# A change to a kernel

A Trainium2 kernel in raw Bass. Each change is traced through the code before it is run; then its result is given, and at the end why.

## The inputs

From the reference program:

~~~python
D_MODEL = 1024
BATCH = 1
SEQ = 256
DEPTH = 1
N_HEADS = 8
HEAD_DIM = 64
ATTN_WIDTH = N_HEADS * HEAD_DIM
ROPE_THETA = 10000.0
MOBA_BLOCK = 256
MOBA_TOPK = 3
Q_CHUNK = 64
SSM_GROUP_SIZE = 16
SSM_GROUPS = 32
SSM_WIDTH = SSM_GROUPS * SSM_GROUP_SIZE
SSM_STATE = 64
DT_MIN = 0.001
DT_MAX = 0.1
IN_WIDTH = SSM_WIDTH + 3 * ATTN_WIDTH + 2 * D_MODEL
N_EXPERTS = 32
TOP_K = 4
D_FF = D_MODEL
SWIGLU_ALPHA = 1.702
SWIGLU_LIMIT = 7.0
MOE_BLOCK = 128
NORM_EPS = 1e-6
NEG_INF = -1e30
DEPTH_2 = 2
NEG_INF_2 = -1e30
TINY = 1e-30
D_FF_2 = 2816
Q_BLOCK = 128
MLA_HEADS = 8
MLA_NOPE = 64
MLA_ROPE = 32
MLA_V = 64
MLA_Q_LORA = 256
MLA_KV_LORA = 128
GLA_HEADS = 4
GLA_DK = 64
GLA_DV = 128
GLA_GATE_RANK = 16
GLA_GATE_TAU = 16.0
GLA_CHUNK = 64
NSA_HEADS = 16
NSA_KV_GROUPS = 4
NSA_HEAD_DIM = 64
NSA_CMP_LEN = 32
NSA_CMP_STRIDE = 16
NSA_CMP_HIDDEN = 128
NSA_SEL_LEN = 64
NSA_TOP_N = 16
NSA_WINDOW = 512
NSA_Q_BLOCK = 64
NSA_FORCE_SCORE = 1e4
HY_IN = sum(HY_SPLITS)
def setup_inputs(seed=0):
    out = dict(first_inputs(seed))
    for name, value in second_inputs(seed + 1).items():
        if name != "x":
            out[name + "_2"] = value
    return out
def setup_inputs(seed=0):
    import zlib
    import numpy as np
    out = dict(_drawn_inputs(seed))
    spreads = {}
    factors = {'ffn_post_g': 3.179,
     'ssm_lam_re': 200.0,
     'b_gate': 8.0,
     'b_up': 8.0,
     'b_down': 8.0,
     'ffn_norm_2': 3.745,
     'mix_norm_2': 3.271,
     'mla_q_norm_2': 8.0,
     'mla_kv_norm_2': 8.0,
     'gla_b_a_2': 3.35,
     'gla_out_norm_2': 7.688,
     'nsa_pos_k_2': 21.42,
     'final_norm_2': 22.846,
     'nsa_pos_v_2': 23.142,
     'ssm_c_re': 4.657}
    for name, (base, spread) in spreads.items():
        noise = np.random.default_rng([zlib.crc32(name.encode()), seed]).standard_normal(out[name].shape)
        drawn = base * np.exp(spread * noise) if base else spread * noise
        out[name] = jnp.asarray(drawn.astype(out[name].dtype))
    for name, factor in factors.items():
        out[name] = (out[name] * factor).astype(out[name].dtype)
    return out
~~~

## The kernel

This version passes the check below. Parts that the changes do not touch are left out, as marked.

~~~python
from contextlib import ExitStack
import numpy as np
import concourse.bass as bass
from concourse import mybir
F32 = mybir.dt.float32
F32R = mybir.dt.float32r
BF16 = mybir.dt.bfloat16
I32 = mybir.dt.int32
ALU = mybir.AluOpType
ACT = mybir.ActivationFunctionType
AX_X = mybir.AxisListType.X
P = 128
S = 256
TT = S // P
D = 1024
KT = D // P
# ... lines 17 to 19 left out
E = 32
# ... lines 21 to 23 left out
STEP_COLS = 256
STEP_TILES = STEP_COLS // P
STEP_GATE = KT * STEP_COLS
STEP_WIDTH = 2 * STEP_GATE + STEP_TILES * D
MOE_SLOTS = 64
# ... lines 29 to 39 left out
PIECE = STEP_GATE
FFN_STEPS = DFF2 // STEP_COLS
# ... lines 42 to 47 left out
HEADS, HD = 8, 64
MLA_H, MLA_NOPE, MLA_ROPE, MLA_V = 8, 64, 32, 64
MLA_QK = MLA_NOPE + MLA_ROPE
Q_LORA, KV_LORA = 256, 128
GLA_H, GLA_DK, GLA_DV, GLA_RANK, GLA_TAU, CHUNK = 4, 64, 128, 16, 16.0, 64
NCH = S // CHUNK
NSA_H, NSA_G = 16, 4
CMP_LEN, CMP_STRIDE, CMP_HID = 32, 16, 128
N_CMP = (S - CMP_LEN) // CMP_STRIDE + 1
# ... lines 57 to 76 left out
    at, out = 0, {}
# ... lines 78 to 84 left out
ADA_GROUP = 2048
ADA_PARTS = ((0, 1, 2), (3, 4, 5), (6, 7))
ADA_TAIL = 2 * ADA_GROUP + 2 * 512
HYA = Q_LORA + KV_LORA + MLA_ROPE + GLA_RANK
# ... lines 89 to 117 left out
        self.src, self.width, self.slot, self.free, self.landed = src, width, slot, free, landed
class Batch:
    def __init__(self, q, k, v, out, first=True, last=True, gate=None, cmp=None):
        self.q, self.k, self.v, self.out, self.first, self.last, self.gate, self.cmp = q, k, v, out, first, last, gate, cmp
        self.n = self.pair = self.first_n = self.first_pair = None
def plan_ring(sig):
    freed = [None] * 3
    landed = [0] * 3
    plan, order = {}, []
    turn = 0
    def item(name, src, width, done, slot=None):
        nonlocal turn
        if slot is None:
            slot = turn % 3
            turn += 1
        landed[slot] += 16
        plan[name] = Item(src, width, slot, freed[slot], landed[slot])
        order.append(plan[name])
        freed[slot] = done
# ... lines 137 to 158 left out
    before = list(order)
# ... lines 160 to 162 left out
    def ffn(q):
        base = FFN_STEPS * q
        for m in range(FFN_STEPS):
            item(f"ffn{q}_{m}", ("ffn", q * FFN_STEPS + m), SLOT, (sig["ffn_down_lo"], base + m + 1))
    ffn(0)
    for j in range(4):
# ... lines 169 to 182 stand in the diff
    lo, hi = PARAM_AT[name]
    return k["params"][:, lo + (a or 0):(lo + b if b is not None else hi)]
def con(k, name, a=None, b=None):
    lo, hi = CONST_AT[name]
    return k["consts"][:, lo + (a or 0):(lo + b if b is not None else hi)]
# ... lines 188 to 209 left out
def ada_tensor(k, pe, j):
    s = k["sig"]
    g, part = divmod(j, 3)
# ... lines 213 to 215 left out
    for kk, kt in enumerate(ADA_PARTS[part]):
# ... lines 217 to 220 left out
def ada_vector(k, dve, g):
# ... lines 222 to 224 left out
    bias, gain = (k["ring"][it.slot][:, 2 * ADA_GROUP + i * 512:2 * ADA_GROUP + (i + 1) * 512] for i in range(2))
# ... lines 226 to 241 left out
        mm = pe.matmul(k["ps"][6][:, 4 * c:4 * c + 4], k["ada_r"][:, 0, c * P:(c + 1) * P], con(k, "ident")[:, 0:P:32], start=True, stop=True)
# ... lines 243 to 248 left out
    at = 4 * (kt % 4) + kt // 4
# ... lines 250 to 263 left out
    at = (2 + 2 * g) * D + c * 512
# ... lines 265 to 284 left out
    for part in (PI_HI, PI_MID, PI_LO):
# ... lines 286 to 301 left out
def norm_stats_scalar(k, act, i):
    s = k["sig"]
    for t in range(TT):
        act.wait_ge(s["x_ready"], 2 * i + t + 1)
        act.activation(k["xn"][:, t, :], k["x"][:, t, :], ACT.Square, accum_out=k["ss"][:, t:t + 1]).then_inc(s["sumsq"], 1)
    act.wait_ge(s["meansq"], i + 1)
    act.activation(k["ss"][:, 2:4], k["ss"][:, 2:4], ACT.Sqrt).then_inc(s["root"], 1)
def stream_at(i):
    return 4 + 4 * (i - 2)
# ... lines 311 to 317 stand in the diff
def token_scale_vector(k, dve, i, squared=False):
    s, vs = k["sig"], k["vs"]
    dve.wait_ge(s["sumsq"], 2 * i + 2)
    dve.tensor_scalar(k["ss"][:, 2:4], k["ss"][:, 0:2], 1.0 / D, EPS, ALU.mult, ALU.add).then_inc(s["meansq"], 1)
    dve.wait_ge(s["root"], i + 1)
    if squared:
        vs.mark(dve.reciprocal(k["ss"][:, 4:6], k["ss"][:, 2:4]))
        vs.wait()
        dve.tensor_tensor(k["ss"][:, 6:8], k["ss"][:, 4:6], k["ss"][:, 4:6], ALU.mult).then_inc(s["xn_ready"], 2)
    else:
        dve.reciprocal(k["ss"][:, 4:6], k["ss"][:, 2:4]).then_inc(s["xn_ready"], 2)
def mixer_norm_scalar(k, act, i, gain):
    s = k["sig"]
    for b in range(2):
# ... lines 332 to 338 stand in the diff
    s = k["sig"]
    act.wait_ge(s["gcol_done"], 1)
    for b in range(2):
        act.wait_ge(s["xT_ready"], b + 1)
        for kk in range(2):
            kt = 2 * b + kk
            gain, shift = modulation(k, kt)
            ins = act.activation(k["hT"][:, kt, :], k["ps"][b][:, kk * S:(kk + 1) * S], ACT.Identity, scale=gain, bias=shift)
        ins.then_inc(s["hT_act"], 1)
def first_norm_vector(k, dve):
    s = k["sig"]
    dve.wait_ge(s["gcol_done"], 1)
    for b in range(2, 4):
        dve.wait_ge(s["xT_ready"], b + 1)
        for kk in range(2):
            kt = 2 * b + kk
# ... lines 355 to 382 stand in the diff
    dve.wait_ge(s["sumsq"], 2 * i + 2)
    dve.tensor_scalar(k["ss"][:, 2:4], k["ss"][:, 0:2], 1.0 / D, EPS, ALU.mult, ALU.add).then_inc(s["meansq"], 1)
# ... lines 385 to 387 left out
    for t in range(TT):
        dve.tensor_scalar(k["xn"][:, t, :], k["x"][:, t, :], k["ss"][:, 4 + t:5 + t], None, ALU.mult).then_inc(s["xn_ready"], 1)
def mixer_norm_vector(k, dve, i, gain):
    s = k["sig"]
    for b in range(2, 4):
# ... lines 393 to 416 stand in the diff
    for b in range(4):
        for kk in range(2):
            for t in range(TT):
# ... lines 420 to 428 stand in the diff
        u = base + 2 * j + t
        if kt == 0:
# ... lines 431 to 436 stand in the diff
def project_read(k, eng, t, base, dsts, part=None, banks=(0, 1, 2, 3), norm=None):
    s = k["sig"]
    for j in part or range(len(dsts)):
# ... lines 440 to 444 left out
        if norm is not None:
            eng.wait_ge(s["xn_ready"], 2 * norm + 2)
        scale = k["ss"][:, 4 + t:5 + t] if norm is not None else 1.0
        if t == 0:
            eng.activation(d, bank, ACT.Copy, scale=scale).then_inc(s["proj_act"], 1)
        elif norm is not None:
            eng.tensor_scalar(d, bank, scale, None, ALU.mult).then_inc(s["proj_dve"], 1)
# ... lines 452 to 458 left out
        for ff in range(2):
# ... lines 460 to 564 left out
        at = i * n + q * SSM_Q + jj
# ... lines 566 to 652 left out
        for n_, (c, trig, part) in enumerate(((0, 0, 0), (1, 1, 1), (2, 0, 1), (2, 1, 0))):
# ... lines 654 to 679 left out
        for ff in range(2):
# ... lines 681 to 708 left out
        for src, n, col in pieces:
# ... lines 710 to 719 left out
        src = k["ps"][b % 4][0:n, 0:cols]
# ... lines 721 to 738 left out
    mask, ident = k["mask_b"][:, 0, :], k["mask_b"][:, 1, :]
# ... lines 740 to 742 left out
        banks = [k["ps"][2 * (u.n % 3) + side] for side in range(2)]
# ... lines 744 to 778 left out
def attend_vector(k, dve, batches, scale):
# ... lines 780 to 783 left out
        banks = k["banks"][:, 2 * b:2 * b + 2, :]
# ... lines 785 to 789 left out
    def normalise(u):
# ... lines 791 to 799 left out
        for side in range(2):
            for t, (lo, hi) in enumerate(((0, P), (P, 3 * P))):
                p = k["prob"][:, u.n % 2, side, lo:hi]
                ins = dve.tensor_scalar(p, p, st[:, 3, t, side:side + 1], None, ALU.mult)
# ... lines 804 to 810 left out
def attend_scalar(k, act, batches, scale):
    s = k["sig"]
    def exps(u):
# ... lines 814 to 817 left out
        for side in range(2):
            for t, (lo, hi) in enumerate(((0, P), (P, 3 * P))):
                ins = act.activation(k["prob"][:, u.n % 2, side, lo:hi], k["ps"][2 * (u.n % 3) + side][:, lo:hi], ACT.Exp, bias=st[:, 1, t, side:side + 1], scale=scale,
# ... lines 821 to 858 left out
        g, at = h // (NSA_H // NSA_G), 3 * h
# ... lines 860 to 876 left out
        for ff in range(2):
# ... lines 878 to 897 left out
def merge_vector(k, dve):
    s, vs = k["sig"], k["vs"]
    for u in range(KT):
        dve.wait_ge(s["merge_sig"], u + 1)
        m = k["msig"][:, u % 2, :]
# ... lines 903 to 912 stand in the diff
        for kt in range(KT):
            mm = pe.matmul(bank[:, :], src[:, kt, t * P:(t + 1) * P], k["ring"][it.slot][:, kt * 512:(kt + 1) * 512], start=kt == 0, stop=kt == KT - 1)
        mm.then_inc(s["out_ready"], 1)
def sqrt_table_scalar(k, act):
    act.activation(k["spare"][:, :], k["one_row"][:, 0:1], ACT.Sqrt)
def post_norm_scalar(k, act, sem, sem_at, src, done, base):
    s = k["sig"]
    for u in range(4):
        if sem is not None:
            act.wait_ge(sem, sem_at[u])
        half, t = divmod(u, 2)
        act.activation(k["junk"][:, :], src(half, t), ACT.Square, accum_out=k["ss4"][:, t, half:half + 1]).then_inc(done, 1)
        act.wait_ge(done, u + 1)
    act.wait_ge(s["post_mean"], base + 1)
    act.activation(k["ss"][:, 2:4], k["ss"][:, 2:4], ACT.Sqrt).then_inc(s["post_root"], 1)
def post_norm_vector(k, dve, src, done, base, row):
    s, vs = k["sig"], k["vs"]
    def gained(u):
        half, t = divmod(u, 2)
        dve.wait_ge(done, u + 1)
        g = k["rows"][:, row * D + half * 512:row * D + (half + 1) * 512]
        vs.mark(dve.tensor_tensor(k["xn"][:, t, half * 512:(half + 1) * 512], src(half, t), g, ALU.mult))
# ... lines 935 to 937 left out
    vs.mark(dve.tensor_tensor(k["ss"][:, 0:2], k["ss4"][:, :, 0], k["ss4"][:, :, 1], ALU.add))
    vs.wait()
    dve.tensor_scalar(k["ss"][:, 2:4], k["ss"][:, 0:2], 1.0 / D, EPS, ALU.mult, ALU.add).then_inc(s["post_mean"], 1)
# ... lines 941 to 944 left out
    for t in range(TT):
        dve.scalar_tensor_tensor(out=k["x"][:, t, :], in0=k["xn"][:, t, :], scalar=k["ss"][:, 4 + t:5 + t], in1=k["x"][:, t, :], op0=ALU.mult, op1=ALU.add).then_inc(s["x_ready"], 1)
def moe_norm_scalar(k, act):
    s = k["sig"]
    for t in range(TT):
        act.wait_ge(s["moe_done"], t + 1)
        act.activation(k["junk_row"][:, :], k["total"][:, t, :], ACT.Square, accum_out=k["ss"][:, t:t + 1]).then_inc(s["post_square"], 1)
        act.wait_ge(s["post_square"], t + 1)
    act.wait_ge(s["post_mean"], 2)
    act.activation(k["ss"][:, 2:4], k["ss"][:, 2:4], ACT.Sqrt).then_inc(s["post_root"], 1)
def moe_norm_vector(k, dve):
# ... lines 956 to 958 left out
    vs.mark(dve.tensor_tensor(k["xn"][:, 0, :], k["total"][:, 0, :], g, ALU.mult))
    dve.wait_ge(s["post_square"], 2)
    dve.tensor_scalar(k["ss"][:, 2:4], k["ss"][:, 0:2], 1.0 / D, EPS, ALU.mult, ALU.add).then_inc(s["post_mean"], 1)
    vs.mark(dve.tensor_tensor(k["xn"][:, 1, :], k["total"][:, 1, :], g, ALU.mult))
# ... lines 963 to 972 stand in the diff
        self.first = self.last = None
# ... lines 974 to 984 left out
        self.at = {e.v: e for e in events}
# ... lines 986 to 999 left out
def moe_plan():
    units, events, plan = [], [], []
    for a in range(MOE_SWEEPS):
        new, done = len(units), len(events)
        for p, kind in enumerate(MOE_KINDS):
# ... lines 1005 to 1007 left out
            order = [(u, i) for i in range(2) for u in group if not (u.light and i)]
# ... lines 1009 to 1020 left out
def moe_stream():
    out, last = [], {}
    for a, plan in enumerate(MOE_PLAN):
        for w in plan.slots:
            use = [(e, j) for e in plan.events if e.v == w for parts in e.gate_parts for j in parts]
            use += [(e, j) for e in plan.events if e.down_at == w for j in e.down_parts]
            for e, j in use:
                piece = (a, e.unit.p, j)
# ... lines 1029 to 1047 left out
    at = 16 + 4 * (kt % 4) + kt // 4
    return k["fcol"][:, at:at + 1]
def router_shift(k, kt):
    at = 2 + 4 * (kt % 4) + kt // 4
    return k["fcol"][:, at:at + 1]
def router_weights_scalar(k, act):
# ... lines 1054 to 1058 left out
    for kt in range(KT):
        ins = act.activation(k["wr"][:, kt * E:(kt + 1) * E], k["params"][:, lo + kt * E:lo + (kt + 1) * E], ACT.Copy, scale=router_gain(k, kt))
# ... lines 1061 to 1064 left out
    for kt in range(KT):
        mm = pe.matmul(k["ps"][3][:, 0:E], router_shift(k, kt).to_broadcast([P, P]), k["params"][:, lo + kt * E:lo + (kt + 1) * E], start=kt == 0, stop=kt == KT - 1)
# ... lines 1067 to 1085 left out
        dve.tensor_copy(k["hT"][:, 0:4, t * P:(t + 1) * P], k["ps"][2 * t][:, :].rearrange("p (a b) -> p a b", a=4)).then_inc(s["hT_dve"], 1)
# ... lines 1087 to 1091 left out
    dve.tensor_scalar(k["ss"][:, 2:4], k["ss"][:, 0:2], 1.0 / D, EPS, ALU.mult, ALU.add).then_inc(s["meansq"], 1)
# ... lines 1093 to 1099 left out
    xn = k["xn"][:, t, :]
# ... lines 1101 to 1120 left out
        for kt in range(KT):
# ... lines 1122 to 1126 left out
        mm = pe.matmul(k["ps"][6][:, t * E:(t + 1) * E], k["lgT"][:, t * P:(t + 1) * P], con(k, "fold"), start=True, stop=True)
# ... lines 1128 to 1159 left out
        for half in range(2):
# ... lines 1161 to 1169 left out
        vs.mark(dve.scalar_tensor_tensor(out=lg[:, t, :], in0=k["ps"][6][:, t * E:(t + 1) * E], scalar=k["ss"][:, 4 + t:5 + t], in1=k["router_c"][:, :], op0=ALU.mult, op1=ALU.add))
# ... lines 1171 to 1205 left out
    dve.tensor_copy(k["order"][0:1, :], k["ps"][7][0:1, E:2 * E]).then_inc(s["router_dve"], 1)
# ... lines 1207 to 1217 left out
        ins = dve.tensor_scalar(k["wtok"][:, t, :], k["wtok"][:, t, :], k["stat"][:, 0, 6 + t:7 + t], None, ALU.mult)
# ... lines 1219 to 1249 left out
    for half in range(2):
# ... lines 1251 to 1254 left out
    for half in range(2):
# ... lines 1256 to 1306 left out
        for kt in range(KT):
# ... lines 1308 to 1314 left out
        at = u.n % 2 * MOE_SLOTS
# ... lines 1316 to 1374 left out
        base = moe_back(plan, u, t)
# ... lines 1376 to 1379 left out
        for half in range(2):
# ... lines 1381 to 1416 left out
    base = moe_back(plan, u, t)
# ... lines 1418 to 1422 left out
    for half in range(2):
        total = k["total"][:, t, half * 512:(half + 1) * 512]
        ins = dve.tensor_tensor(total, total, k["ps"][base + half][:, :], ALU.add)
# ... lines 1426 to 1493 left out
def moe_scalar(k, act, sweep):
# ... lines 1495 to 1497 left out
    def gathered(q):
# ... lines 1499 to 1501 left out
        for b in range(2):
            ins = act.activation(k["xeT"][:, q % 2, 4 * b:4 * b + 4, :].rearrange("p a b -> p (a b)"), k["ps"][4 + b][:, :], ACT.Copy)
# ... lines 1504 to 1543 left out
def moe_sync(k, sp, sweep):
# ... lines 1545 to 1548 left out
    for n, (a, p, j) in enumerate(MOE_STREAM):
# ... lines 1550 to 1558 left out
        elif n == 6:
            sp.wait_ge(s["y_init"], 2)
        elif n == 7:
# ... lines 1562 to 1568 stand in the diff
    def gate_up(m, piece):
        n = base + m
# ... lines 1571 to 1582 stand in the diff
                h = [k[part][:, kt, t * P:(t + 1) * P] for part in ("hT_hi", "hT_lo")]
                mm = split_product(pe, k["ps"][2 * (n % 2) + t][:, :], h, w, kt == 0, kt == KT - 1)
# ... lines 1585 to 1588 left out
        for ff in range(STEP_TILES):
# ... lines 1590 to 1592 left out
    def down(m):
# ... lines 1594 to 1599 left out
        def product(ff, t, half):
            acts = [k[part][:, ff, t * P:(t + 1) * P] for part in ("act_hi", "act_lo")]
            at = ff * D + half * 512
# ... lines 1603 to 1613 stand in the diff
                    for half in range(2):
                        mm = product(ff, t, half)
            mm.then_inc(s["down_done"], 1)
# ... lines 1617 to 1627 left out
def ffn_weights_low(k, dve, q, m, piece):
    s = k["sig"]
    n = FFN_STEPS * q + m
    dve.wait_ge(*((s["ffn_down_hi"], n + 1) if piece == 2 else (s["ffn_w_hi"], 2 * n + piece + 1)))
    w = k["ring"][k["plan"][f"ffn{q}_{m}"].slot][:, piece * PIECE:(piece + 1) * PIECE]
    low_part(dve, k["ffn_lo"][:, piece, :], w, k["ffn_hi"][:, piece, :]).then_inc(s["ffn_down_lo"] if piece == 2 else s["ffn_w_lo"], 1)
def ffn_vector(k, dve, q, gain):
    s, vs = k["sig"], k["vs"]
    base = FFN_STEPS * q
    def weights_low(m, piece):
        ffn_weights_low(k, dve, q, m, piece)
    def swiglu(m):
        n = base + m
        banks = [k["ps"][2 * (n % 2) + t] for t in range(TT)]
# ... lines 1642 to 1644 left out
            vs.mark(dve.scalar_tensor_tensor(out=sg, in0=banks[t][:, 0:STEP_COLS], scalar=k["ss"][:, 6 + t:7 + t], in1=sg, op0=ALU.mult, op1=ALU.mult))
        vs.wait()
        for t in range(TT):
            sg = k["sg"][:, t * STEP_COLS:(t + 1) * STEP_COLS]
            ins = dve.tensor_tensor(sg, sg, banks[t][:, STEP_COLS:2 * STEP_COLS], ALU.mult)
        ins.then_inc(s["gu_drained"], 1)
    def turned_low(m):
# ... lines 1652 to 1660 stand in the diff
    weights_low(1, 1)
    for m in range(FFN_STEPS):
        weights_low(m, 2)
        turned_low(m)
        if m + 2 < FFN_STEPS:
            weights_low(m + 2, 0)
        if m + 1 < FFN_STEPS:
# ... lines 1668 to 1676 stand in the diff
def ffn_weights_high(k, act, q, m, piece):
    s = k["sig"]
    n = FFN_STEPS * q + m
    it = k["plan"][f"ffn{q}_{m}"]
    act.wait_ge(k["landed"][it.slot], it.landed)
    if piece == 2:
        act.wait_ge(s["down_done"], downs_at(q, m))
    elif n >= 1:
        act.wait_ge(s["gu_ready"], 2 * (n - 1) + piece + 1)
    act.activation(k["ffn_hi"][:, piece, :], k["ring"][it.slot][:, piece * PIECE:(piece + 1) * PIECE], ACT.Copy).then_inc(s["ffn_down_hi"] if piece == 2 else s["ffn_w_hi"], 1)
def ffn_scalar(k, act, q, gain):
    s = k["sig"]
    base = FFN_STEPS * q
    def weights_high(m, piece):
        ffn_weights_high(k, act, q, m, piece)
    def sigmoid(m):
        n = base + m
        act.wait_ge(s["gu_ready"], 2 * n + 2)
        for t in range(TT):
            ins = act.activation(k["sg"][:, t * STEP_COLS:(t + 1) * STEP_COLS], k["ps"][2 * (n % 2) + t][:, 0:STEP_COLS], ACT.Sigmoid, scale=k["ss"][:, 4 + t:5 + t])
        ins.then_inc(s["sig_ready"], 1)
    def turned_high(m):
        n = base + m
# ... lines 1700 to 1708 stand in the diff
    sigmoid(0)
    weights_high(1, 1)
    for m in range(FFN_STEPS):
        weights_high(m, 2)
        turned_high(m)
        if m + 2 < FFN_STEPS:
            weights_high(m + 2, 0)
        if m + 1 < FFN_STEPS:
# ... lines 1717 to 1722 stand in the diff
        for half in range(2):
            u = 2 * t + half
            act.wait_ge(s["x_ready"], stream_at(8) + u + 1)
# ... lines 1726 to 1728 left out
        act.activation(k["ss"][:, 2 + t:3 + t], k["ss"][:, 2 + t:3 + t], ACT.Sqrt).then_inc(s["root"], 1)
def final_vector(k, dve):
    s, vs = k["sig"], k["vs"]
    dve.wait_ge(s["final_loaded"], 16)
    def gained(u):
        t, half = divmod(u, 2)
        cols = slice(half * 512, (half + 1) * 512)
        dve.wait_ge(s["x_ready"], stream_at(8) + u + 1)
        vs.mark(dve.tensor_tensor(k["xn"][:, t, cols], k["x"][:, t, cols], k["final_row"][:, cols], ALU.mult))
    def mean(t):
        dve.wait_ge(s["sumsq"], 16 + 2 * t + 2)
        vs.mark(dve.tensor_tensor(k["ss"][:, t:t + 1], k["ss4"][:, t, 0:1], k["ss4"][:, t, 1:2], ALU.add))
        vs.wait()
        dve.tensor_scalar(k["ss"][:, 2 + t:3 + t], k["ss"][:, t:t + 1], 1.0 / D, EPS, ALU.mult, ALU.add).then_inc(s["meansq"], 1)
    def finish(t):
# ... lines 1744 to 1746 left out
        dve.tensor_scalar(k["xn"][:, t, :], k["xn"][:, t, :], k["ss"][:, 4 + t:5 + t], None, ALU.mult).then_inc(s["xn_ready"], 1)
# ... lines 1748 to 1754 left out
    gained(2)
    finish(0)
# ... lines 1757 to 1769 stand in the diff
    for t in range(TT):
        act.wait_ge(s["proj_act"], 5)
# ... lines 1772 to 1787 left out
            dve.tensor_scalar(k["lora_n"][:, t, lo:lo + w], k["hya"][:, t, lo:lo + w], k["small"][:, 8 + 2 * c + t:9 + 2 * c + t], None, ALU.mult)\
# ... lines 1789 to 1853 left out
    at = (2 * t + h // 2) * P
# ... lines 1855 to 1859 left out
        mm = pe.matmul(k["ps"][6][:, c * S:(c + 1) * S], k["params"][0:GLA_RANK, wa + c * P:wa + (c + 1) * P], k["gaT"][0:GLA_RANK, :], start=True, stop=True)
# ... lines 1861 to 1902 left out
        vs.mark(dve.tensor_scalar(z[:, c, :], k["ps"][6][:, c * S:(c + 1) * S], k["params"][:, ba + c:ba + c + 1], None, ALU.add))
# ... lines 1904 to 1948 left out
        vs.mark(dve.tensor_tensor(k["hyr"][:, t, :], k["hyr"][:, t, :], k["rsig"][:, t, :], ALU.mult))
# ... lines 1950 to 1983 left out
        kd = k["kd"][:, t, w, :, :, :]
# ... lines 1985 to 2005 left out
        for kt in range(KT):
# ... lines 2007 to 2015 left out
    at = 4096 + 384
# ... lines 2017 to 2019 left out
        mm = pe.matmul(k["ps"][6][0:N_CMP, g * HD:(g + 1) * HD], k["hidT"][:, 0, g * N_CMP:(g + 1) * N_CMP], w[:, at:at + HD], start=True, stop=True)
# ... lines 2021 to 2024 left out
        mm = pe.matmul(k["ps"][7][quad:quad + 32, h // 8 * HD:(h // 8 + 1) * HD], k["hid_v"][:, g, :, :].rearrange("p a b -> p (a b)"), w[:, at + HD:at + 2 * HD], start=True, stop=True)
# ... lines 2026 to 2028 left out
        mm = pe.transpose(k["ps"][4][:, g * N_CMP:(g + 1) * N_CMP], k["kcmp"][0:N_CMP, g, :, :].rearrange("p a b -> p (a b)"), con(k, "ident")[0:N_CMP, 0:N_CMP])
# ... lines 2030 to 2040 left out
    for half in range(2):
# ... lines 2042 to 2078 left out
    add, one = con(k, "cmp_add"), con(k, "cmp_one")
# ... lines 2080 to 2112 left out
        ins = act.activation(k["gates"][:, t, :], k["ps"][6][:, 48 * t:48 * (t + 1)], ACT.Sigmoid, scale=k["ss"][:, 4 + t:5 + t])
# ... lines 2114 to 2120 left out
def program(nc, src, out):
    ctx = ExitStack()
    with ctx:
        def sem(name):
            return ctx.enter_context(nc.semaphore(name))
        k = {"src": src}
        k["sig"] = {n: sem(n) for n in SIGNALS}
# ... lines 2128 to 2130 left out
        k["banks"] = ctx.enter_context(nc.psum_tensor("bank", [P, 8, 512], F32))
        k["ps"] = [k["banks"][:, i, :] for i in range(8)]
        def place(stack, name, shape, dt=F32):
# ... lines 2134 to 2203 left out
        first = dict(k)
# ... lines 2205 to 2243 left out
        ffn = ExitStack()
# ... lines 2245 to 2251 left out
        ffn.close()
        hy = ExitStack()
# ... lines 2254 to 2261 stand in the diff
                            ("ge", [P, 3, 2, S]), ("gdec", [P, 2, NCH]), ("kdecT", [P, 2, S]), ("qintraT", [P, 2, S]), ("qinterT", [P, 2, S]),
                            ("kdec", [P, TT, 2, P]), ("AT", [P, 2, 4, P]), ("state", [P, 2, 3, P])):
# ... lines 2264 to 2267 left out
        for name, shape in (("mk", [P, TT, 768]), ("mqT", [P, MLA_H, S]), ("mkT", [P, MLA_H, S]), ("prob", [P, 2, 2, 3 * P]), ("probT", [P, 2, 2, 3 * P])):
            place2(a, second, name, shape)
        a.close()
# ... lines 2271 to 2277 stand in the diff
        a = ExitStack()
        for name, shape in (("kcvT", [P, 4, S]), ("blk", [P, CMP_LEN, NSA_G, N_CMP]), ("hidT", [P, 2, NSA_G * N_CMP]), ("hid_v", [P, NSA_G, 2, 16]), ("kcr", [P, S]), ("kcmp", [P, NSA_G, 2, HD]),
                            ("kcmpT", [P, NSA_G, N_CMP])):
# ... lines 2281 to 2287 stand in the diff
        block = ctx.enter_context(nc.Block())
        f = first
        gain = {}
# ... lines 2291 to 2296 left out
        moba, mla, nsa = moba_batches(f), mla_batches(second), nsa_batches(third)
# ... lines 2298 to 2329 left out
        def _(act):
# ... lines 2331 to 2383 left out
            end_phase(k, act, 3)
            turn_read(second, act, mla_turn_jobs(second)[1], 12, 0)
# ... lines 2386 to 2393 stand in the diff
            turn_read(third, act, nsa_turn_jobs(third)[1], 20, 0)
            cmp_scalar(third, act)
            end_phase(k, act, 4)
# ... lines 2397 to 2402 stand in the diff
        @block.vector
        def _(dve):
# ... lines 2405 to 2462 left out
            turn_read(second, dve, gla_turn_jobs(second)[1], 10, 1)
            end_phase(k, dve, 3)
# ... lines 2465 to 2477 stand in the diff
            mixer_norm_vector(k, dve, 6, gain["mix", 1])
            project_read(third, dve, 1, 16, [third["nq"][:, :, 0:512], third["nq"][:, :, 512:1024], third["kcv"], third["nkv"], third["nwv"]], norm=6)
            dve.wait_ge(s["proj_dve"], 13)
            nsa_rows(third, dve, k["vs"], 1, s["nsa_dve"], k["tmp_dve"])
            turn_read(third, dve, nsa_turn_jobs(third)[1], 20, 1)
# ... lines 2483 to 2491 stand in the diff
        def _(pe):
            s = k["sig"]
# ... lines 2494 to 2500 left out
            pe.wait_ge(s["hT_act"], 2)
            pe.wait_ge(s["hT_dve"], 2)
# ... lines 2503 to 2509 left out
            attend_tensor(f, pe, moba)
            merge_tensor(f, pe)
# ... lines 2512 to 2526 stand in the diff
            turn_tensor(second, pe, hy_turn_jobs(second)[0], 4)
            turned(k, pe, 10)
# ... lines 2529 to 2536 left out
            pe.wait_ge(s["mla_pool"], 1)
            turn_tensor(second, pe, mla_turn_jobs(second)[0], 12)
# ... lines 2539 to 2551 stand in the diff
            pe.wait_ge(s["proj_dve"], 13)
            turn_tensor(third, pe, nsa_turn_jobs(third)[0], 20)
            turned(k, pe, 30)
            cmp_tensor(third, pe)
            pe.wait_ge(s["cmp_p"], 2)
# ... lines 2557 to 2564 stand in the diff
            s = k["sig"]
            for each in (k, f, second, third):
# ... lines 2567 to 2630 left out
def layout(a):
# ... lines 2632 to 2669 left out
    for g in range(3):
        cols = slice(g * ADA_GROUP, (g + 1) * ADA_GROUP)
        by_kt = by_tile(w["ada_w"][:, cols])
        for part, kts in enumerate(ADA_PARTS):
# ... lines 2674 to 2686 left out
    hy = w["hy_w_in_2"]
# ... lines 2688 to 2705 left out
def kernel(**inputs):
# ... lines 2707 to 2710 left out
    src = {n: nc.dram_tensor(f"in_{n}", v.shape, mybir.dt.from_np(v.dtype), kind="ExternalInput").ap() for n, v in arrays.items()}
# ... lines 2712 to 2715 left out
~~~

## The check

Each version is built for the chip and then run in the instruction-level simulator with its race detector on. The run must end, and the outputs must be finite and agree with the reference within bounds. A version can fail by a data race, a semaphore race, a deadlock, NaN or inf, wrong values, a read of memory that it has not written, or a refusal by the build. The simulator fills memory that was never written with NaN and refuses most reads of bytes that still belong to an earlier tile. The race detector takes semaphore waits and drains, with what follows from them, as order. Queue order serves between TensorE's matmuls and transposes, except in the row-tile case below; on another engine it does not order a compute instruction's write after an earlier compute instruction's read, whatever the distance. It also counts as data races, when nothing orders them, two engines on one PSUM bank and 32-partition quadrant, reads included; two matmuls from different row tiles of one tiling mode into one bank and quadrant; and two Pool instructions in which different Q7 cores both read or both write the same 16 partitions, the cores being counted from each operand's start partition. A wait on an engine's compute instruction covers its earlier compute instructions. Most reads of SBUF or PSUM bytes last written under another tensor's name are refused, padding included.

## Change 1, to the kernel above

~~~diff
--- before.py
+++ after.py
@@ -169,14 +169,14 @@
         item(f"hy{j}", ("hy_in", j), HYA * KT if j == 0 else 4096, (sig["proj_ready"], 8 + 2 * j + 2))
     item("lora", ("lora", 0), 2 * 768 + 1024, (sig["lora_ready"], 8))
     for j in range(2):
-        item(f"hy_out{j}", ("hy_out", j), 4096, (sig["out_ready"], 4 + 3 + j))
+        item(f"hy_out{j}", ("hy_out", j), 4096, (sig["out_ready"], 4 + 2 * j + 2))
     ffn(1)
     ffn(2)
     for j in range(5):
         item(f"nsa{j}", ("nsa_in", j), 4096, (sig["proj_ready"], 16 + 2 * j + 2))
     item("nsa_c", ("nsa_c", 0), 4096 + 384 + 128, (sig["cmp_kv"], 2))
     for j in range(2):
-        item(f"nsa_out{j}", ("nsa_out", j), 4096, (sig["out_ready"], 8 + 3 + j))
+        item(f"nsa_out{j}", ("nsa_out", j), 4096, (sig["out_ready"], 8 + 2 * j + 2))
     ffn(3)
     return plan, before, order
 def par(k, name, a=None, b=None):
@@ -311,7 +311,7 @@
 def stream_squares_scalar(k, act, i):
     s = k["sig"]
     for t in range(TT):
-        act.wait_ge(s["x_ready"], stream_at(i) + 2 * t + 2)
+        act.wait_ge(s["x_ready"], stream_at(i) + 3 + t)
         act.activation(k["xn"][:, t, :], k["x"][:, t, :], ACT.Square, accum_out=k["ss"][:, t:t + 1]).then_inc(s["sumsq"], 1)
     act.wait_ge(s["meansq"], i + 1)
     act.activation(k["ss"][:, 2:4], k["ss"][:, 2:4], ACT.Sqrt).then_inc(s["root"], 1)
@@ -332,7 +332,7 @@
         act.wait_ge(s["xT_ready"], 4 * i + b + 1)
         for kk in range(2):
             kt = 2 * b + kk
-            ins = act.activation(k["hT"][:, kt, :], k["ps"][b][:, kk * S:(kk + 1) * S], ACT.Copy, scale=gain[:, kt:kt + 1])
+            ins = act.activation(k["hT"][:, kt, :], turn_bank(k, b)[:, kk * S:(kk + 1) * S], ACT.Copy, scale=gain[:, kt:kt + 1])
         ins.then_inc(s["hT_act"], 1)
     stream_squares_scalar(k, act, i)
 def first_norm_scalar(k, act):
@@ -355,28 +355,27 @@
             gain, shift = modulation(k, kt)
             ins = dve.tensor_scalar(k["hT"][:, kt, :], k["ps"][b][:, kk * S:(kk + 1) * S], gain, shift, ALU.mult, ALU.add)
         ins.then_inc(s["hT_dve"], 1)
-def turn_bank(k, i, b):
-    first = {4: 2, 7: 2}.get(i, 0)
-    return k["ps"][(first + b) % 4]
-def ffn_norm_scalar(k, act, i, gain):
-    s = k["sig"]
-    for b in range(4):
+def quarters(by_half):
+    return [(t, half) for half in range(2) for t in range(TT)] if by_half else [(t, half) for t in range(TT) for half in range(2)]
+def turn_bank(k, b):
+    return k["ps"][(0, 1, 4, 5)[b]]
+def ffn_norm_scalar(k, act, i, gain, half):
+    s = k["sig"]
+    for b in range(2 * half, 2 * half + 2):
         act.wait_ge(s["xT_ready"], 4 * i + b + 1)
         for kk in range(2):
             kt = 2 * b + kk
-            ins = act.activation(k["hT_hi"][:, kt, :], turn_bank(k, i, b)[:, kk * S:(kk + 1) * S], ACT.Copy, scale=gain[:, kt:kt + 1])
-        if b % 2 == 1:
-            ins.then_inc(s["hT_act"], 1)
-def ffn_norm_vector(k, dve, i, gain):
-    s = k["sig"]
-    for b in range(4):
-        dve.wait_ge(s["hT_act"], 2 * i + b // 2 + 1)
+            ins = act.activation(k["hT_hi"][:, kt, :], turn_bank(k, b)[:, kk * S:(kk + 1) * S], ACT.Copy, scale=gain[:, kt:kt + 1])
+    ins.then_inc(s["hT_act"], 1)
+def ffn_norm_vector(k, dve, i, gain, half):
+    s = k["sig"]
+    dve.wait_ge(s["hT_act"], 2 * i + half + 1)
+    for b in range(2 * half, 2 * half + 2):
         for kk in range(2):
             kt = 2 * b + kk
-            ins = dve.scalar_tensor_tensor(out=k["hT_lo"][:, kt, :], in0=turn_bank(k, i, b)[:, kk * S:(kk + 1) * S], scalar=gain[:, kt:kt + 1],
+            ins = dve.scalar_tensor_tensor(out=k["hT_lo"][:, kt, :], in0=turn_bank(k, b)[:, kk * S:(kk + 1) * S], scalar=gain[:, kt:kt + 1],
                                            in1=k["hT_hi"][:, kt, :].bitcast(F32), op0=ALU.mult, op1=ALU.subtract)
-        if b % 2 == 1:
-            ins.then_inc(s["hT_dve"], 1)
+    ins.then_inc(s["hT_dve"], 1)
 def norm_rows_vector(k, dve, i):
     s = k["sig"]
     vs = k["vs"]
@@ -393,24 +392,18 @@
         dve.wait_ge(s["xT_ready"], 4 * i + b + 1)
         for kk in range(2):
             kt = 2 * b + kk
-            ins = dve.tensor_scalar(k["hT"][:, kt, :], k["ps"][b][:, kk * S:(kk + 1) * S], gain[:, kt:kt + 1], None, ALU.mult)
+            ins = dve.tensor_scalar(k["hT"][:, kt, :], turn_bank(k, b)[:, kk * S:(kk + 1) * S], gain[:, kt:kt + 1], None, ALU.mult)
         ins.then_inc(s["hT_dve"], 1)
     token_scale_vector(k, dve, i)
-def stream_turn_tensor(k, pe, i):
-    s = k["sig"]
-    for b in range(4):
-        if b % 2 == 0:
-            pe.wait_ge(s["x_ready"], stream_at(i) + 3 + b // 2)
+def stream_turn_tensor(k, pe, i, half):
+    s = k["sig"]
+    pe.wait_ge(s["x_ready"], stream_at(i) + 2 * half + 2)
+    for b in range(2 * half, 2 * half + 2):
         for kk in range(2):
             for t in range(TT):
                 kt = 2 * b + kk
-                mm = pe.transpose(turn_bank(k, i, b)[:, (kk * 2 + t) * P:(kk * 2 + t + 1) * P], k["x"][:, t, kt * P:(kt + 1) * P], con(k, "ident"))
+                mm = pe.transpose(turn_bank(k, b)[:, (kk * 2 + t) * P:(kk * 2 + t + 1) * P], k["x"][:, t, kt * P:(kt + 1) * P], con(k, "ident"))
         mm.then_inc(s["xT_ready"], 1)
-def mixer_norm_tensor(k, pe, i):
-    s = k["sig"]
-    stream_turn_tensor(k, pe, i)
-    pe.wait_ge(s["hT_act"], 2 * i + 2)
-    pe.wait_ge(s["hT_dve"], 2 * i + 2)
 def norm_turn_tensor(k, pe, i):
     s = k["sig"]
     pe.wait_ge(s["xn_ready"], 2 * i + 2)
@@ -420,9 +413,12 @@
                 kt = 2 * b + kk
                 mm = pe.transpose(k["ps"][b][:, (kk * 2 + t) * P:(kk * 2 + t + 1) * P], k["xn"][:, t, kt * P:(kt + 1) * P], con(k, "ident"))
         mm.then_inc(s["xT_ready"], 1)
-def project_tensor(k, pe, names, base, ncols, src, kts, start, part=None, banks=(0, 1, 2, 3)):
-    s = k["sig"]
-    for m in part or range(2 * kts * len(names)):
+def project_tensor(k, pe, names, base, ncols, src, kts, start, part=None, banks=(0, 1, 2, 3), norm=None):
+    s = k["sig"]
+    steps = list(part or range(2 * kts * len(names)))
+    if norm is not None:
+        steps[:2 * KT] = [t * KT + kt for half in range(2) for t in range(TT) for kt in range(half * KT // 2, (half + 1) * KT // 2)]
+    for at, m in enumerate(steps):
         (j, t), kt = divmod(m // kts, 2), m % kts
         it = k["plan"][names[j]]
         n = ncols[j]
@@ -431,6 +427,12 @@
             pe.wait_ge(k["landed"][it.slot], it.landed)
             if u - len(banks) >= start:
                 pe.wait_ge(s["proj_act"] if t == 0 else s["proj_dve"], (u - len(banks)) // 2 + 1)
+        if norm is not None and at == 0:
+            pe.wait_ge(s["hT_act"], 2 * norm + 2)
+        if norm is not None and at == 2:
+            stream_turn_tensor(k, pe, norm, 1)
+        if norm is not None and at == KT:
+            pe.wait_ge(s["hT_dve"], 2 * norm + 2)
         mm = pe.matmul(k["ps"][banks[u % len(banks)]][:, 0:n], src[:, kt, t * P:(t + 1) * P], k["ring"][it.slot][:, kt * n:(kt + 1) * n], start=kt == 0, stop=kt == kts - 1)
         if kt == kts - 1:
             mm.then_inc(s["proj_ready"], 1)
@@ -903,10 +905,11 @@
         vs.mark(dve.tensor_tensor(m, m, k["ps"][2 * (u % 2) + 1][:, :], ALU.mult))
         vs.wait()
         dve.tensor_tensor(k["catT"][:, u, :], m[:, 0:S], m[:, S:2 * S], ALU.add).then_inc(s["merged"], 1)
-def out_tensor(k, pe, names, src, by_token):
-    s = k["sig"]
-    order = [(t, half) for t in range(TT) for half in range(2)] if by_token else [(t, half) for half in range(2) for t in range(TT)]
-    for t, half in order:
+def out_tensor(k, pe, names, src, nxt=None):
+    s = k["sig"]
+    for u, (t, half) in enumerate(quarters(True)):
+        if nxt is not None and u == 3:
+            stream_turn_tensor(k, pe, nxt, 0)
         it = k["plan"][names[half]]
         pe.wait_ge(k["landed"][it.slot], it.landed)
         bank = k["ps"][4 + 2 * half + t]
@@ -963,10 +966,9 @@
     dve.wait_ge(s["post_root"], 2)
     vs.mark(dve.reciprocal(k["ss"][:, 4:6], k["ss"][:, 2:4]))
     vs.wait()
-    for t in range(TT):
-        for half in range(2):
-            cols = slice(half * 512, (half + 1) * 512)
-            dve.scalar_tensor_tensor(out=k["x"][:, t, cols], in0=k["xn"][:, t, cols], scalar=k["ss"][:, 4 + t:5 + t], in1=k["x"][:, t, cols], op0=ALU.mult, op1=ALU.add).then_inc(s["x_ready"], 1)
+    for t, half in quarters(True):
+        cols = slice(half * 512, (half + 1) * 512)
+        dve.scalar_tensor_tensor(out=k["x"][:, t, cols], in0=k["xn"][:, t, cols], scalar=k["ss"][:, 4 + t:5 + t], in1=k["x"][:, t, cols], op0=ALU.mult, op1=ALU.add).then_inc(s["x_ready"], 1)
 class Unit:
     def __init__(self, n, p, at, width):
         self.n, self.p, self.at, self.width, self.light = n, p, at, width, width == 32
@@ -1562,7 +1564,8 @@
             sp.wait_ge(s["moe_bias"], 1)
         slot = n % MOE_RING
         sp.dma_start(k["pieces"][slot][:, :], k["src"]["moe"][bass.ds(MOE_PIECES * e[p] + j, 1), :, :].rearrange("o p n -> (o p) n")).then_inc(k["moe_landed"][slot], 16)
-def ffn_tensor(k, pe, q):
+FFN_NORM = (2, 4, 5, 7)
+def ffn_tensor(k, pe, q, nxt=None):
     s = k["sig"]
     base = FFN_STEPS * q
     half_kt = KT // 2
@@ -1571,12 +1574,14 @@
         pe.wait_ge(s["ffn_w_hi"], 2 * n + piece + 1)
         pe.wait_ge(s["ffn_w_lo"], 2 * n + piece + 1)
         if m == 0:
-            i = (2, 4, 5, 7)[q]
+            i = FFN_NORM[q]
             pe.wait_ge(s["hT_act"], 2 * i + piece + 1)
             pe.wait_ge(s["hT_dve"], 2 * i + piece + 1)
         if piece == 0 and n >= 1:
             pe.wait_ge(s["act_ready"], n)
         for kk in range(half_kt):
+            if m == 0 and piece == 0 and kk == 2:
+                stream_turn_tensor(k, pe, FFN_NORM[q], 1)
             kt = piece * half_kt + kk
             w = [k[part][:, piece, kk * 512:(kk + 1) * 512] for part in ("ffn_hi", "ffn_lo")]
             for t in range(TT):
@@ -1603,11 +1608,12 @@
             return split_product(pe, k["ps"][4 + 2 * half + t][:, :], acts, [k[part][:, 2, at:at + 512] for part in ("ffn_hi", "ffn_lo")],
                                  m == 0 and ff == 0, last and ff == STEP_TILES - 1)
         if last:
-            for t in range(TT):
-                for half in range(2):
-                    for ff in range(STEP_TILES):
-                        mm = product(ff, t, half)
-                    mm.then_inc(s["down_done"], 1)
+            for u, (t, half) in enumerate(quarters(q < 3)):
+                if nxt is not None and u == 3:
+                    stream_turn_tensor(k, pe, nxt, 0)
+                for ff in range(STEP_TILES):
+                    mm = product(ff, t, half)
+                mm.then_inc(s["down_done"], 1)
         else:
             for ff in range(STEP_TILES):
                 for t in range(TT):
@@ -1652,9 +1658,11 @@
         n = base + m
         dve.wait_ge(s["actT_hi"], n + 1)
         low_part(dve, k["act_lo"][:, :, :].rearrange("p a b -> p (a b)"), k["ps"][2 * (n % 2)][:, :], k["act_hi"][:, :, :].rearrange("p a b -> p (a b)")).then_inc(s["act_ready"], 1)
-    i = (2, 4, 5, 7)[q]
-    ffn_norm_vector(k, dve, i, gain)
-    weights_low(0, 1)
+    i = FFN_NORM[q]
+    if q == 0:
+        ffn_norm_vector(k, dve, i, gain, 0)
+        weights_low(0, 1)
+    ffn_norm_vector(k, dve, i, gain, 1)
     weights_low(1, 0)
     token_scale_vector(k, dve, i, True)
     swiglu(0)
@@ -1668,9 +1676,12 @@
             swiglu(m + 1)
         if m + 2 < FFN_STEPS:
             weights_low(m + 2, 1)
+        elif m + 2 == FFN_STEPS and q == 1:
+            ffn_weights_low(k, dve, 2, 0, 0)
+            ffn_weights_low(k, dve, 2, 0, 1)
 def ffn_add_vector(k, dve, q, u):
     s = k["sig"]
-    t, half = divmod(u, 2)
+    t, half = quarters(q < 3)[u]
     dve.wait_ge(s["down_done"], downs_at(q, FFN_STEPS - 1) + u + 1)
     x = k["x"][:, t, half * 512:(half + 1) * 512]
     dve.scalar_tensor_tensor(out=x, in0=k["ps"][4 + 2 * half + t][:, :], scalar=0.5, in1=x, op0=ALU.mult, op1=ALU.add).then_inc(s["x_ready"], 1)
@@ -1700,9 +1711,11 @@
         act.wait_ge(s["actT_ready"], n + 1)
         act.wait_ge(s["down_done"], downs_at(q, m))
         act.activation(k["act_hi"][:, :, :].rearrange("p a b -> p (a b)"), k["ps"][2 * (n % 2)][:, :], ACT.Copy).then_inc(s["actT_hi"], 1)
-    i = (2, 4, 5, 7)[q]
-    ffn_norm_scalar(k, act, i, gain)
-    weights_high(0, 1)
+    i = FFN_NORM[q]
+    ffn_norm_scalar(k, act, i, gain, 0)
+    if q == 0:
+        weights_high(0, 1)
+    ffn_norm_scalar(k, act, i, gain, 1)
     weights_high(1, 0)
     stream_squares_scalar(k, act, i)
     act.wait_ge(s["xn_ready"], 2 * i + 2)
@@ -1717,6 +1730,9 @@
             sigmoid(m + 1)
         if m + 2 < FFN_STEPS:
             weights_high(m + 2, 1)
+        elif m + 2 == FFN_STEPS and q == 1:
+            ffn_weights_high(k, act, 2, 0, 0)
+            ffn_weights_high(k, act, 2, 0, 1)
 def final_scalar(k, act):
     s = k["sig"]
     for t in range(TT):
@@ -1757,13 +1773,12 @@
     mean(1)
     gained(3)
     finish(1)
-def add_out_vector(k, dve, base):
-    s = k["sig"]
-    for u in range(4):
-        t, half = divmod(u, 2)
-        dve.wait_ge(s["out_ready"], base + u + 1)
-        x = k["x"][:, t, half * 512:(half + 1) * 512]
-        dve.tensor_tensor(x, x, k["ps"][4 + 2 * half + t][:, :], ALU.add).then_inc(s["x_ready"], 1)
+def out_add_vector(k, dve, base, u):
+    s = k["sig"]
+    t, half = quarters(True)[u]
+    dve.wait_ge(s["out_ready"], base + u + 1)
+    x = k["x"][:, t, half * 512:(half + 1) * 512]
+    dve.tensor_tensor(x, x, k["ps"][4 + 2 * half + t][:, :], ALU.add).then_inc(s["x_ready"], 1)
 def lora_norm_scalar(k, act):
     s = k["sig"]
     n = 0
@@ -2254,8 +2269,8 @@
         second = dict(k)
         def place2(stack, target, name, shape):
             target[name] = stack.enter_context(nc.sbuf_tensor(f"{name}_{'h' if target is second else 'n'}", shape, F32))
-        for name, shape in (("hya", [P, TT, HYA]), ("hyb", [P, TT, 512]), ("hyv", [P, TT, 512]), ("hyr", [P, TT, 512]), ("lora_n", [P, TT, 384]),
-                            ("loraT", [P, 3, S]), ("mq", [P, TT, 768]), ("mkv", [P, TT, 1024]), ("catT", [P, KT, S]), ("tmp_pool", [P, 4, 128])):
+        for name, shape in (("hya", [P, TT, HYA]), ("hyb", [P, TT, 512]), ("hyv", [P, TT, 512]), ("hyr", [P, TT, 512]), ("beside", [P, 2 * PIECE - TT * (HYA + 3 * 512)]), ("catT", [P, KT, S]), ("lora_n", [P, TT, 384]),
+                            ("loraT", [P, 3, S]), ("mq", [P, TT, 768]), ("mkv", [P, TT, 1024]), ("tmp_pool", [P, 4, 128])):
             place2(hy, second, name, shape)
         a = ExitStack()
         for name, shape in (("gqT", [P, 2, S]), ("gkT", [P, 2, S]), ("gaT", [P, S]), ("gz", [P, 2, S]), ("gla", [P, 2, S]), ("gb", [P, 2, S]), ("gd", [P, 2, S]),
@@ -2271,7 +2286,7 @@
         hy.close()
         third = dict(k)
         ns = ExitStack()
-        for name, shape in (("nq", [P, TT, 1024]), ("kcv", [P, TT, 512]), ("nkv", [P, TT, 512]), ("nwv", [P, TT, 512]), ("kd", [P, TT, 2, NSA_G, 2, HD]),
+        for name, shape in (("nq", [P, TT, 1024]), ("kcv", [P, TT, 512]), ("nkv", [P, TT, 512]), ("catT", [P, KT, S]), ("nwv", [P, TT, 512]), ("kd", [P, TT, 2, NSA_G, 2, HD]),
                             ("tmp_pool", [P, 4, 512]), ("nqT", [P, 8, S]), ("ksT", [P, 4, S]), ("kwT", [P, 4, S]), ("gates", [P, TT, 48]),
                             ("vcmp", [P, 2, 2 * HD]), ("cp", [P, TT, NSA_H, 16]), ("cpT", [P, 2, S]), ("cs", [P, TT, NSA_H])):
             place2(ns, third, name, shape)
@@ -2281,7 +2296,7 @@
             place2(a, third, name, shape)
         a.close()
         a = ExitStack()
-        for name, shape in (("catT", [P, KT, S]), ("prob", [P, 2, 2, 3 * P]), ("probT", [P, 2, 2, 3 * P])):
+        for name, shape in (("prob", [P, 2, 2, 3 * P]), ("probT", [P, 2, 2, 3 * P])):
             place2(a, third, name, shape)
         a.close()
         ns.close()
@@ -2386,8 +2401,8 @@
             attend_scalar(second, act, mla, MLA_QK ** -0.5)
             act.wait_ge(s["out_ready"], 5)
             ffn_weights_high(k, act, 1, 0, 0)
+            ffn_weights_high(k, act, 1, 0, 1)
             ffn_scalar(k, act, 1, gain["ffn", 1])
-            ffn_weights_high(k, act, 2, 0, 0)
             ffn_scalar(k, act, 2, gain["ffn", 2])
             mixer_norm_scalar(k, act, 6, gain["mix", 1])
             project_read(third, act, 0, 16, [third["nq"][:, :, 0:512], third["nq"][:, :, 512:1024], third["kcv"], third["nkv"], third["nwv"]], norm=6)
@@ -2397,6 +2412,7 @@
             attend_scalar(third, act, nsa, HD ** -0.5)
             act.wait_ge(s["out_ready"], 9)
             ffn_weights_high(k, act, 3, 0, 0)
+            ffn_weights_high(k, act, 3, 0, 1)
             ffn_scalar(k, act, 3, gain["ffn", 3])
             sqrt_table_scalar(k, act)
             final_scalar(k, act)
@@ -2465,13 +2481,18 @@
             mla_rows(second, dve, k["vs"], 1, s["mla_dve"], k["tmp_dve"])
             turn_read(second, dve, mla_turn_jobs(second)[1], 12, 1)
             attend_vector(second, dve, mla, MLA_QK ** -0.5)
-            dve.wait_ge(s["out_ready"], 5)
             ffn_weights_low(k, dve, 1, 0, 0)
-            add_out_vector(k, dve, 4)
+            out_add_vector(second, dve, 4, 0)
+            ffn_weights_low(k, dve, 1, 0, 1)
+            for u in range(1, 3):
+                out_add_vector(second, dve, 4, u)
+            ffn_norm_vector(k, dve, 4, gain["ffn", 1], 0)
+            out_add_vector(second, dve, 4, 3)
             ffn_vector(k, dve, 1, gain["ffn", 1])
-            ffn_weights_low(k, dve, 2, 0, 0)
-            for u in range(4):
+            for u in range(3):
                 ffn_add_vector(k, dve, 1, u)
+            ffn_norm_vector(k, dve, 5, gain["ffn", 2], 0)
+            ffn_add_vector(k, dve, 1, 3)
             ffn_vector(k, dve, 2, gain["ffn", 2])
             for u in range(4):
                 ffn_add_vector(k, dve, 2, u)
@@ -2483,9 +2504,13 @@
             cmp_vector(third, dve)
             end_phase(k, dve, 4)
             attend_vector(third, dve, nsa, HD ** -0.5)
-            dve.wait_ge(s["out_ready"], 9)
             ffn_weights_low(k, dve, 3, 0, 0)
-            add_out_vector(k, dve, 8)
+            out_add_vector(third, dve, 8, 0)
+            ffn_weights_low(k, dve, 3, 0, 1)
+            for u in range(1, 3):
+                out_add_vector(third, dve, 8, u)
+            ffn_norm_vector(k, dve, 7, gain["ffn", 3], 0)
+            out_add_vector(third, dve, 8, 3)
             ffn_vector(k, dve, 3, gain["ffn", 3])
             final_vector(k, dve)
         @block.tensor
@@ -2512,15 +2537,14 @@
             router_columns_tensor(f, pe)
             pe.wait_ge(s["merged"], KT)
             pe.wait_ge(s["gcol_done"], 2)
-            out_tensor(f, pe, ["w_out0", "w_out1"], f["catT"], False)
+            out_tensor(f, pe, ["w_out0", "w_out1"], f["catT"])
             router_const_tensor(f, pe)
             router_tensor(f, pe)
             sort_tensor(f, pe)
             sweeps(f, pe, moe_tensor)
-            stream_turn_tensor(k, pe, 2)
-            ffn_tensor(k, pe, 0)
-            mixer_norm_tensor(k, pe, 3)
-            project_tensor(second, pe, [f"hy{j}" for j in range(4)], 8, [HYA, 512, 512, 512], k["hT"], KT, 8)
+            stream_turn_tensor(k, pe, 2, 0)
+            ffn_tensor(k, pe, 0, nxt=3)
+            project_tensor(second, pe, [f"hy{j}" for j in range(4)], 8, [HYA, 512, 512, 512], k["hT"], KT, 8, norm=3)
             pe.wait_ge(s["lora_n"], 4)
             pe.wait_ge(s["proj_act"], 8)
             pe.wait_ge(s["proj_dve"], 8)
@@ -2539,13 +2563,10 @@
             turned(k, pe, 20)
             attend_tensor(second, pe, mla)
             pe.wait_ge(s["o_copied"], 8)
-            out_tensor(second, pe, ["hy_out0", "hy_out1"], second["catT"], True)
-            stream_turn_tensor(k, pe, 4)
-            ffn_tensor(k, pe, 1)
-            stream_turn_tensor(k, pe, 5)
-            ffn_tensor(k, pe, 2)
-            mixer_norm_tensor(k, pe, 6)
-            project_tensor(third, pe, [f"nsa{j}" for j in range(5)], 16, [512] * 5, k["hT"], KT, 16)
+            out_tensor(second, pe, ["hy_out0", "hy_out1"], second["catT"], nxt=4)
+            ffn_tensor(k, pe, 1, nxt=5)
+            ffn_tensor(k, pe, 2, nxt=6)
+            project_tensor(third, pe, [f"nsa{j}" for j in range(5)], 16, [512] * 5, k["hT"], KT, 16, norm=6)
             pe.wait_ge(s["nsa_dve"], 1)
             pe.wait_ge(s["nsa_pool"], 1)
             pe.wait_ge(s["proj_act"], 13)
@@ -2557,8 +2578,7 @@
             end_phase(k, pe, 4)
             attend_tensor(third, pe, nsa)
             pe.wait_ge(s["o_copied"], 16)
-            out_tensor(third, pe, ["nsa_out0", "nsa_out1"], third["catT"], True)
-            stream_turn_tensor(k, pe, 7)
+            out_tensor(third, pe, ["nsa_out0", "nsa_out1"], third["catT"], nxt=7)
             ffn_tensor(k, pe, 3)
         @block.gpsimd
         def _(pool):
~~~

### Trace

1. The diff, in order.
 - Ring plan: release counts of `hy_out{j}`/`nsa_out{j}` become `+ 2*j + 2`.
 - `stream_squares_scalar`: the `x_ready` threshold becomes `stream_at(i) + 3 + t`.
 - Norm functions: `turn_bank` becomes banks (0,1,4,5); the FFN norms run per half.
 - `stream_turn_tensor` takes a half; `mixer_norm_tensor` goes.
 - `project_tensor`: gains `norm`, reorders 16 steps, places a turn and waits inside.
 - `out_tensor`, `moe_norm_vector`, last `down`, `ffn_add_vector`, `out_add_vector`: order by `quarters`.
 - FFN weights: `(q,0,1)` for q=1,3 and both first pieces of q=2 are prepared earlier.
 - SBUF: `beside` is added; `catT` moves in `second` and `third`.
 - Engine bodies: calls follow the above.

2. Ring release. `quarters(True)` is (0,0),(1,0),(0,1),(1,1), so `hy_out0` serves u=0,1 and `hy_out1` serves u=2,3. Last reads come at `out_ready` 4+2=6 and 4+4=8. The new values are 6 and 8; for NSA, 10 and 12. They match.

3. Stream order. For i=4, `stream_at(4)`=12. Increments 13 and 14 complete columns 0..511 of both token tiles, 15 completes token tile 0, 16 completes tile 1. The half turn waits 14 or 16, and the squares wait 15 and 16. Half 0 transposes kt 0..3, which are columns 0..511. The squares overwrite `xn`; for i=2 the MoE update reads `xn[:, 0]` in its first and third instruction, before x_ready 7, and the fourth reads `xn[:, 1]`, before 8. Covered.

4. Does PE wait for something behind itself in `out_tensor`? At u=3 it has issued u=0..2, giving `out_ready` 5,6,7, then needs x_ready 14. DVE first runs `ffn_weights_low(k, dve, 1, 0, 0)`, needing `ffn_w_hi` 2·11+1=23. ACT produces that after `out_ready` 5, with gu_ready 21 from the previous FFN. `ffn1_0` is three ring items after `lora`, so its slot is freed by `lora_ready`, long past. DVE adds 0, 1, 2, then `ffn_norm_vector(..., 0)` waits hT_act 9, which ACT gives after xT_ready 18. PE gives that before u=3. PE then runs u=3 with no wait on the norm, DVE adds 3, and x_ready is 16. No cycle here.

5. FFN entry, q=1, n=11. `gate_up` piece 0 waits ffn_w 23, hT_act 9, hT_dve 9, does kk=0,1, then turns half 1 on x_ready 16. ACT's half 1 gives hT_act 10, DVE's gives hT_dve 10; PE piece 1 waits both and `ffn_w` 24. ACT wrote piece 1 before `ffn_scalar`, and DVE's low part follows add 0. ACT's `weights_high(1, 0)` after the norm needs gu_ready 23, which piece 0 supplies. For q=0 the order is half 0, `(0,1)`, half 1 on both engines; PE's piece 0 needs only half 0. It closes likewise.

6. PSUM banks. Gate-up uses 2·(n%2)+t: q=0 and q=2 start at n=0 and 22, banks 0,1; q=1 and q=3 at 11 and 33, banks 2,3. With banks 0,1, PE waits hT_act and hT_dve for half 0 before overwriting what was turned there. Half 1 goes to banks 4,5, last read by adds u=0,1, and the x_ready +4 wait covers those adds. The next down products into 4,5 follow PE's waits for hT_act/hT_dve 2i+2 in piece 1.

7. Turning during the last down. For q=0, n=10 used banks 0,1, with the turned activation in bank 0. ACT copies it, DVE's `low_part` reads it and signals `act_ready`. The wait inside `down` is in lines 1594–1599, left out. Independently, the turn's x_ready +2 wait follows DVE adds queued after those DVE reads, which waited `actT_hi` from ACT. So readers of banks 0,1 are ordered before the transposes. Open sums stay in banks 4..7, separate from 0,1, so `first_mm` bit clearing, which the Trainium skill's PSUM page describes as per bank and quadrant, cannot touch them.

8. `project_tensor`, norm=3. The 16 steps are t0 kt0..3, t1 kt0..3, t0 kt4..7, t1 kt4..7. Step 0 waits hT_act 8, so ACT has left banks 0,1 and kt0..3 are written. At step 2 half 1 is turned into 4,5; step 8 waits hT_dve 8, before kt 4. Two sums stand open in banks 0 and 1, each with its own start. `proj_ready` still rises t0 then t1. For norm=6 the same holds with 14.

9. Early weights for q=2. At m=9 ACT has run `sigmoid(10)`, which waited gu_ready 2·21+2=44. `weights_high(2,0,0)` and `(0,1)` need 43 and 44. `ffn2_0` takes the slot of `ffn1_8`, freed by `ffn_down_lo` 20, already signalled by DVE at m=8. The removed calls between FFNs gave piece 0 once; still once per piece, counts 45 and 46 in order.

10. Do early weights overwrite live `hy` data? HYA=432, so hya+hyb+hyv+hyr = 2·1968 = 3936 elements, plus `beside` 160 = 4096 = 2·PIECE; `catT` fills 4096..6144, one PIECE. In `third`, nq 2048 + kcv 1024 + nkv 1024 = 4096, `catT` next. This fits `ffn_hi` being first with pieces 0,1 clear of `catT`; the FFN placements at 2245–2251 are left out. Piece 2 is written after `sigmoid(0)`, hence after PE's out products. DVE lost `out_ready` 5, but its low part waits `ffn_w_hi`, which follows ACT's own `out_ready` 5.

11. Names and space. `third["catT"]` keeps one tensor and its writers. Printed `third` is 16768 + 4020 = 20788 elements against `second`'s 11776 + 8704 = 20480; growth over the previous peak of these two is about 1.9 KB per partition. The total depends on left-out placements.

12. Final FFN, q=3. `quarters(False)` is used by both PE and `ffn_add_vector`, and `final_vector` reads with divmod by t. Consistent.

13. Weighing. Counts, banks and cycles all close. The riskiest new access is the early write of `ffn_hi` piece 1 while `catT` is still being read; `("beside", [P, 2 * PIECE - TT * (HYA + 3 * 512)])` before `catT` closes it in `second`, and the reordered list in `third`. Remaining doubt lies in unseen placements. A pass is forecast.

Verdict before the run: it passes the check (chance of passing: 83 in 100).

### Result

The version passed the check. It also gave the right result on a Trainium2 chip.

## Why change 1 passed

A near version failed with a data race:

~~~text
RaceCondition: Single-core race (core 0)
WRITE(ffn_hi) without proper synchronization with prior op READ(catT_h) which is PE instruction #4334, but this WRITE is only synchronized with PE instructions through #4325.
Prior Instruction I-33240 :  PE Matmult wait:S[landed2]>=208 out=[dt.float32@bank_set+3072:[[4096, 128], [1, 512]]] in=[dt.float32@slot2_set:[[6144, 128], [1, 512]], dt.float32@catT_h_set:[[2048, 128], [1, 128]]] start_tensor_calc=True stop_tensor_calc=False tile_size=(128, 128) tile_position=(0, 0) 
[cut]
~~~

From that version to this one:

~~~diff
--- before.py
+++ after.py
@@ -2270,5 +2270,5 @@
         def place2(stack, target, name, shape):
             target[name] = stack.enter_context(nc.sbuf_tensor(f"{name}_{'h' if target is second else 'n'}", shape, F32))
-        for name, shape in (("hya", [P, TT, HYA]), ("hyb", [P, TT, 512]), ("hyv", [P, TT, 512]), ("hyr", [P, TT, 512]), ("catT", [P, KT, S]), ("lora_n", [P, TT, 384]),
+        for name, shape in (("hya", [P, TT, HYA]), ("hyb", [P, TT, 512]), ("hyv", [P, TT, 512]), ("hyr", [P, TT, 512]), ("beside", [P, 2 * PIECE - TT * (HYA + 3 * 512)]), ("catT", [P, KT, S]), ("lora_n", [P, TT, 384]),
                             ("loraT", [P, 3, S]), ("mq", [P, TT, 768]), ("mkv", [P, TT, 1024]), ("tmp_pool", [P, 4, 128])):
             place2(hy, second, name, shape)
~~~

The tightest place is the early `ffn_weights_high(k, act, 1, 0, 1)`. ACT issues it behind `act.wait_ge(s["out_ready"], 5)`, which covers only the first of four quarters; the other three still read `catT`.

Order does not save it; address does. `hya`, `hyb`, `hyv` and `hyr` take 864 + 3·1024 = 3936 elements, while pieces 0 and 1 of `ffn_hi` take 2·2048 = 4096. `beside` fills the missing 160, so `catT` starts where piece 1 ends, provided `ffn_hi` and `hya` share a base. Those placements are left out; the message supports them.

Without `beside`, `catT` covers 3936..5984 and piece 1 overwrites the first 160 columns of its kt 0. The named read fits: `catT_h` from its start, 128 columns, into `bank_set+3072`, that is bank 6, quarter (0, 1), kt 0. #4325 to #4334 is nine instructions: quarter u=1's eight matmuls, then u=2's first. So #4325 is the matmul that raised `out_ready` to 5. The writer is likely ACT's piece 1; the message names only `ffn_hi`.

The race checker's rule, shown by the message, decides: such a write needs a wait covering the read. The kernel before the change prepared piece 1 after the norm, which waited for transposes queued behind `out_tensor`.

The trace in hindsight. The forecast was right. Step 10 decided it: it computed 3936 + 160 = 4096 and named `beside` as what keeps piece 1 off `catT`. It rested on the left-out base of `ffn_hi`, which it said; the near version's message now supports that base.

Step 11 is false in "`second`'s 11776 + 8704 = 20480". The GLA group, from `gqT` to `state`, is larger: 3328 + 5384 = 8712, so that peak is 20488. The old peak was 11616 + 8712 = 20328, so growth to 20788 is 460 elements, 1840 bytes. The pass settles the space doubt.

Step 6's "last read by adds u=0,1" does not hold for i=2: the four updates in `moe_norm_vector` read `xn`, not PSUM, and banks 4,5 were last used by the MoE sweeps, most of whose code is left out.

Step 7 left the wait inside `down` unseen and closed through the adds instead.

To carry over. When a weight write is moved ahead of the last reads of a buffer whose space it may reuse, and its wait covers only part of those reads, add up both layouts in elements and check that the written piece shares none of the bytes still being read.
